# Trunk of a gated window-pooling layer and a latent-compressed attention layer

A Trainium2 kernel in Tile, and a series of changes to it. Each change is traced through the code, then its result is given.

The first layer forms most of its input projection with seven-product block matmuls, pools each group over a causal window, gates it and adds the result to the residual in `xr`. The second layer builds `xkv` (32 "a" tiles) and `xb` (32 "b" tiles), the latents, and sixteen gates kept in DRAM as `gates`, then runs attention in eight groups of two heads. Preparation pieces, leftover gates and the first output products stand in one list, `fill`; `fill_to` emits them between the `score_unit`, `exp_unit`, `pt_unit` and `pv_unit` calls by estimated time. A loop over `block[begin:]` then chains the PE, Activation and DVE instructions of that region in emitted order with `tc.add_manual_dep`. Weights pass through three `raw` slots and are split into high and low F32R parts on Activation and DVE.

## The inputs

The reference program's inputs, by name, type and shape:

~~~text
x: float32 [1, 512, 2048]
positions: int32 [1, 512]
a_norm_g: float32 [1, 2048]
a_w_in: float32 [1, 2048, 8192]
a_w_group: float32 [1, 4, 1024, 1024]
a_scale: float32 [1, 4096]
a_w_out: float32 [1, 4096, 2048]
kv_norm_g: float32 [2048]
kv_w_a: float32 [2048, 576]
kv_latent_g: float32 [512]
kv_w_b: float32 [512, 4096]
k_norm_g: float32 [192]
b_norm_g: float32 [1, 2048]
b_w_in: float32 [1, 2048, 2560]
b_q_latent_g: float32 [1, 512]
b_w_q_b: float32 [1, 512, 3072]
b_q_norm_g: float32 [1, 192]
b_w_out: float32 [1, 2048, 2048]
~~~

## The kernel

This version passes the check below.

~~~python
from contextlib import ExitStack
import concourse.bass as bass
import concourse.tile as tile
from concourse import mybir
from concourse._compat import with_exitstack
F32 = mybir.dt.float32
F32R = mybir.dt.float32r
I32 = mybir.dt.int32
AF = mybir.ActivationFunctionType
ALU = mybir.AluOpType
AX = mybir.AxisListType
P = 128
S = 512
D = 2048
KD = D // P
WA = 4096
NG = 4
WINS = (2, 4, 8, 16)
NH = 16
EPS = 1e-6
PAD = 16
C_GA = 0
C_ASC = C_GA + 16
C_GKV = C_ASC + 32
C_GB = C_GKV + 16
C_GKL = C_GB + 16
C_GQL = C_GKL + 4
C_GKN = C_GQL + 4
C_GQN = C_GKN + 1
C_GKR = C_GQN + 1
C_GQR = C_GKR + 64
C_INV = C_GQR + 64
C_RCNT = C_INV + 32
C_ID = C_RCNT + 16
C_END = C_ID + 128
AHEAD = 2.3
@with_exitstack
def trunk_kernel(
    ctx: ExitStack,
    tc: tile.TileContext,
    xT: bass.AP,
    pos: bass.AP,
    cst: bass.AP,
    awin: bass.AP,
    awg: bass.AP,
    awo: bass.AP,
    wkvc: bass.AP,
    wkvr: bass.AP,
    wkvb: bass.AP,
    bwin: bass.AP,
    wqb: bass.AP,
    bwo: bass.AP,
    outT: bass.AP,
):
    nc = tc.nc
    V, A, G, T = nc.vector, nc.scalar, nc.gpsimd, nc.tensor
    const = ctx.enter_context(tc.tile_pool(name="const", bufs=1))
    rpool = ctx.enter_context(tc.tile_pool(name="rpool", bufs=2))
    spool = ctx.enter_context(tc.tile_pool(name="spool", bufs=4))
    dpool = ctx.enter_context(tc.tile_pool(name="dpool", bufs=16, space=bass.MemoryType.DRAM))
    def xt(shape=(P, S), dt=F32):
        return xpool.tile(list(shape), dt, tag="x", name="xt")
    def qt(shape=(P, S)):
        return qpool.tile(list(shape), F32, tag="q", name="qt")
    def at(dt=F32R, shape=(P, S)):
        return apool.tile(list(shape), dt, tag="a", name="at")
    def bt(shape=(P, S), dt=F32R):
        return bpool.tile(list(shape), dt, tag="b", name="bt")
    ca = ExitStack()
    tp = [None]
    def tt_(n=S, dt=F32):
        return tp[0].tile([P, n], dt, tag="t", name="tt_")
    def mm():
        return ps.tile([P, S], F32, tag="mm", name="mm", bufs=3)
    def sc():
        return ps.tile([P, S], F32, tag="sc", name="sc", bufs=2)
    def tr():
        return ps.tile([P, S], F32, tag="tr", name="tr", bufs=2)
    def f(ap):
        return ap.bitcast(F32)
    def dram():
        return dpool.tile([P, S], F32, tag="scr", name="scr", bufs=64)
    cs = const.tile([P, C_END], F32, name="cs")
    nc.scalar.dma_start(cs, cst)
    ident = cs[:, C_ID:C_ID + P]
    ones = const.tile([P, P], F32, name="ones")
    V.memset(ones, 1.0)
    warm = const.tile([P, 1], F32, name="warm")
    A.activation(warm, ones[:, 0:1], AF.Copy, scale=1.0)
    wloads = []
    def load_w(src, n, parts=None):
        raw = wpool.tile([P, S], F32, tag="raw", name="raw")
        if parts is None:
            hi = wpool.tile([P, S], F32R, tag="whi", name="whi", bufs=4)
            lo = wpool.tile([P, S], F32R, tag="wlo", name="wlo", bufs=4)
        else:
            hi, lo = parts(), parts()
        wloads.append(nc.sync.dma_start(raw[:, :n], src).ins)
        A.copy(hi[:, :n], raw[:, :n])
        V.tensor_tensor(lo[:, :n], raw[:, :n], f(hi[:, :n]), ALU.subtract)
        return hi, lo
    def proj(w, nk, xs, m=P, acc=None):
        acc = acc or mm()
        c = S // m if m == P else 4
        for k0 in range(0, nk, c):
            hi, lo = load_w(w[:, k0 * m:(k0 + c) * m], c * m)
            for j in range(c):
                k = k0 + j
                mm3(acc[:m, :], hi[:, j * m:(j + 1) * m], lo[:, j * m:(j + 1) * m], xs[k],
                    k == 0, k == nk - 1)
        return acc
    def mm3(dst, wh, wl, x, first, last):
        xh, xl = x
        T.matmul(dst, wh, xh, start=first, stop=False)
        T.matmul(dst, wh, xl, start=False, stop=False)
        T.matmul(dst, wl, xh, start=False, stop=last)
    def split(src, hi, lo):
        return A.copy(hi, src), V.tensor_tensor(lo, src, f(hi), ALU.subtract)
    def gsplit(src, gcol, hi, lo):
        g = cs[:, gcol:gcol + 1]
        A.activation(hi, src, AF.Copy, scale=g)
        V.scalar_tensor_tensor(lo, src, g, f(hi), ALU.mult, ALU.subtract)
    def rsqrt(v, y, a, n):
        V.tensor_scalar(y.bitcast(I32), v.bitcast(I32), -0.5, float(0x5F3759DF), ALU.mult, ALU.add)
        V.tensor_scalar(v, v, -0.5, None, ALU.mult)
        for _ in range(3):
            V.tensor_tensor(a, y, y, ALU.mult)
            V.tensor_tensor(a, a, v, ALU.mult)
            V.scalar_tensor_tensor(y, a, 1.5, y, ALU.add, ALU.mult)
    def norm_r(acc, n, p=None):
        p = tr() if p is None else p
        T.matmul(p, ones, acc, start=True, stop=True)
        v, a = tt_(), tt_()
        r = rpool.tile([P, S], F32, tag="r", name="r")
        V.tensor_scalar(v, p, 1.0 / n, EPS, ALU.mult, ALU.add)
        rsqrt(v, r, a, S)
        return r
    post = const.tile([P, 4], I32, name="post")
    nc.scalar.dma_start(post, pos)
    tabs = {}
    def rope_tables():
        pf = const.tile([P, 4], F32, name="pf")
        V.tensor_copy(pf, post)
        half_pi = const.tile([P, 1], F32, name="half_pi")
        V.memset(half_pi, 1.5707963267948966)
        buf = tt_()[:, 0:256].rearrange("p (a t d) -> p a t d", a=2, t=4)
        ang, kk = buf[:, 0], buf[:, 1]
        sn = const.tile([P, 4, 32], F32, name="sn")
        cn = const.tile([P, 4, 32], F32, name="cn")
        for t in range(4):
            V.tensor_scalar(ang[:, t, :], cs[:, C_INV:C_INV + 32], pf[:, t:t + 1], None, ALU.mult)
        two_pi = 6.283185307179586
        c1, c2 = 6.28125, 254.0 / 131072.0
        c3 = two_pi - c1 - c2
        magic = 12582912.0
        for m in (4096.0, 1.0):
            V.tensor_scalar(kk, ang, 1.0 / (two_pi * m), magic, ALU.mult, ALU.add)
            V.tensor_scalar(kk, kk, magic, None, ALU.subtract)
            for c in (c1, c2, c3):
                V.scalar_tensor_tensor(ang, kk, -c * m, ang, ALU.mult, ALU.add)
        V.scalar_tensor_tensor(kk, ang, -1.0, ang, ALU.mult, ALU.max)
        A.activation(sn, ang, AF.Sin, scale=0.5)
        A.activation(cn, kk, AF.Sin, bias=half_pi, scale=-0.5)
        V.scalar_tensor_tensor(cn, cn, 2.0, sn, ALU.mult, ALU.mult)
        V.scalar_tensor_tensor(sn, sn, -2.0, sn, ALU.mult, ALU.mult)
        V.tensor_scalar(sn, sn, 1.0, None, ALU.add)
        tabs["cs"] = (sn, cn)
    def rope_gains(tcos, tsin, gc):
        cos, sin = tabs["cs"]
        g1 = cs[:, gc:gc + 32]
        g2 = cs[:, gc + 32:gc + 64]
        for t in range(4):
            V.tensor_tensor(tcos[:, t, 0:32], cos[:, t, :], g1, ALU.mult)
            V.tensor_tensor(tcos[:, t, 32:64], cos[:, t, :], g2, ALU.mult)
            V.scalar_tensor_tensor(tsin[:, t, 0:32], sin[:, t, :], -1.0, g2, ALU.mult, ALU.mult)
            V.tensor_tensor(tsin[:, t, 32:64], sin[:, t, :], g1, ALU.mult)
    H = 256
    NJ = KD // 2
    tile_ = dict(reuse_waits="tile")
    raws = [None] * (2 * WA // P)
    neg = set()
    ra = [None]
    def pool_tile(src, neg, w):
        up = tt_(PAD + S)
        G.memset(up[:, 0:PAD], 0.0)
        if len(src.shape) == 3:
            dst, r = (a.rearrange("p (h t) -> p h t", h=2) for a in (up[:, PAD:], ra[0]))
        else:
            dst, r = up[:, PAD:], ra[0]
        V.scalar_tensor_tensor(dst, src, -1.0 if neg else 1.0, r, ALU.mult, ALU.mult)
        prev, off = up, PAD
        m = 1
        while m < w:
            ext = w - 2 * m
            nw = S + ext
            nx = tt_(PAD + S)
            V.tensor_tensor(nx[:, 0:nw], prev[:, off - ext:off + S],
                            prev[:, off - ext - m:off + S - m], ALU.add)
            prev, off = nx, ext
            m *= 2
        s = prev
        V.scalar_tensor_tensor(s[:, 0:w - 1], s[:, 0:w - 1], float(w), cs[:, C_RCNT:C_RCNT + w - 1],
                               ALU.mult, ALU.mult)
        pl = tt_()
        V.scalar_tensor_tensor(pl, s[:, 0:S], 1.0 / w, up[:, PAD:], ALU.mult, ALU.subtract)
        return pl
    with ExitStack() as c1:
        xcp = {j: c1.enter_context(tc.tile_pool(name=f"xcp{j}", bufs=1, **tile_)) for j in (4, 2, 6, 5, 3, 1, 0, 7)}
        w7 = c1.enter_context(tc.tile_pool(name="w7", bufs=2, **tile_))
        ps7 = [c1.enter_context(tc.tile_pool(name=f"ps7{i}", bufs=1, space=bass.MemoryType.PSUM, **tile_))
               for i in range(2)]
        xh, xl = [None] * NJ, [None] * NJ
        def x_load(j):
            c = w7.tile([P, 8, H], F32, tag="raw", name="raw", bufs=3)
            nc.sync.dma_start(c[:, 2:8:5, :], xT[2 * j].rearrange("p (h t) -> p h t", h=2))
            return c
        def x_parts(j, c, hp):
            nc.sync.dma_start(c[:, 0:2, :], xT[2 * j + 1].rearrange("p (h t) -> p h t", h=2))
            hl = xcp[j].tile([P, 2, 7, H], F32R, tag="xc", name="xc")
            h, lo = hl[:, 0], hl[:, 1]
            xh[j], xl[j] = h, lo
            h12 = hp.tile([P, H], F32R, tag="h12", name="h12", bufs=NJ)
            l12 = hp.tile([P, H], F32R, tag="l12", name="l12", bufs=NJ)
            gsplit(c[:, 2, :], C_GA + 2 * j, h[:, 2, :], lo[:, 2, :])
            gsplit(c[:, 7, :], C_GA + 2 * j, h12, l12)
            gsplit(c[:, 0:2, :], C_GA + 2 * j + 1, h[:, 0:2, :], lo[:, 0:2, :])
            return h12, l12
        def x_sums(j, c):
            h, lo = xh[j], xl[j]
            for v, k in ((c[:, 2:8:5, :], 2 * j), (c[:, 0:2, :], 2 * j + 1)):
                A.activation(v, v, AF.Copy, scale=cs[:, C_GA + k:C_GA + k + 1])
            V.tensor_tensor(c[:, 3:5, :], c[:, 1:3, :], c[:, 7:8, :].broadcast_to([P, 2, H]), ALU.subtract)
            V.scalar_tensor_tensor(c[:, 5, :], c[:, 4, :], -1.0, c[:, 1, :], ALU.mult, ALU.subtract)
            V.scalar_tensor_tensor(c[:, 6, :], c[:, 5, :], -1.0, c[:, 0, :], ALU.mult, ALU.subtract)
            A.copy(h[:, 3:7, :], c[:, 3:7, :])
            V.tensor_tensor(lo[:, 3:7, :], c[:, 3:7, :], f(h[:, 3:7, :]), ALU.subtract)
        def w_combos(pair, q):
            c = w7.tile([P, 2, 8, P], F32, tag="raw", name="raw", bufs=3)
            for m in range(2):
                load = nc.sync.dma_start(c[:, :, 2 - 2 * m:4 - 2 * m, :],
                                         awin[2 * pair + m][:, q * S:(q + 1) * S].rearrange(
                                             "p (j k n) -> p j k n", j=2, k=2))
            loads.append(load.ins)
            V.tensor_tensor(c[:, :, 4:6, :], c[:, :, 0:1, :].broadcast_to([P, 2, 2, P]),
                            c[:, :, 1:3, :], ALU.add)
            G.tensor_tensor(c[:, :, 6, :], c[:, :, 4, :], c[:, :, 2, :], ALU.add)
            G.tensor_tensor(c[:, :, 7, :], c[:, :, 6, :], c[:, :, 3, :], ALU.add)
            hi = w7.tile([P, 2, 7, P], F32R, tag="hi", name="hi")
            lo = w7.tile([P, 2, 7, P], F32R, tag="lo", name="lo")
            A.copy(hi, c[:, :, 1:8, :])
            V.tensor_tensor(lo, c[:, :, 1:8, :], f(hi), ALU.subtract)
            return hi, lo
        loads = []
        def banks(n):
            return [ps7[n % 2].tile([P, 2, H], F32, tag=f"k{i}", name=f"k{i}") for i in range(4)]
        SEVEN = ((2, 0, 0, 0), (0, 6, 1, 0), (1, 2, 2, 0), (3, 4, 3, 0),
                 (5, 5, 0, 1), (6, 1, 1, 1), (4, 3, 2, 1))
        def seven(ks, w, j):
            hi, lo = w
            for wi, xi, b, h in SEVEN:
                dst = ks[b][:, h, :]
                first, last = j == 0 and h == 0, j == NJ - 1
                T.matmul(dst, hi[:, j % 2, wi, :], xh[j][:, xi, :], start=first, stop=False,
                         skip_group_check=True)
                T.matmul(dst, hi[:, j % 2, wi, :], xl[j][:, xi, :], start=False, stop=False,
                         skip_group_check=True)
                T.matmul(dst, lo[:, j % 2, wi, :], xh[j][:, xi, :], start=False, stop=last,
                         skip_group_check=True)
        def gather(ks, pair):
            e = epool.tile([P, 7, H], F32, tag="e", name="e")
            A.copy(e[:, 6, :], ks[2][:, 0, :])
            V.tensor_tensor(e[:, 0:2, :], e[:, 6:7, :].broadcast_to([P, 2, H]), ks[0], ALU.add)
            V.tensor_tensor(e[:, 2, :], e[:, 1, :], ks[2][:, 1, :], ALU.add)
            V.tensor_tensor(e[:, 3:6:2, :], e[:, 1:3, :], ks[3][:, 0:1, :].broadcast_to([P, 2, H]), ALU.add)
            V.tensor_tensor(e[:, 4:7:2, :], e[:, 2:4, :], ks[1], ALU.add)
            for i, v in enumerate((e[:, 0:7:6, :], e[:, 4:6, :])):
                o = 2 * pair + i
                raws[o] = dram()
                if i:
                    neg.add(o)
                if o < 8:
                    nc.sync.dma_start(raws[o], pool_tile(v, i == 1, WINS[0]))
                else:
                    nc.sync.dma_start(raws[o].rearrange("p (h t) -> p h t", h=2), v)
        accs = banks(1)
        with ExitStack() as c2:
            hp = c2.enter_context(tc.tile_pool(name="hp", bufs=2, **tile_))
            for j in range(NJ):
                c4 = ExitStack()
                if j == 0:
                    c4.enter_context(tc.high_priority())
                c = x_load(j)
                raw = hp.tile([P, 4, 2, P], F32, tag="hraw", name="hraw")
                hi = w7.tile([P, 4, 2, P], F32R, tag="hi", name="hi")
                lo = w7.tile([P, 4, 2, P], F32R, tag="lo", name="lo")
                parts = None
                for m in (0, 2):
                    for o in (m, m + 1):
                        nc.sync.dma_start(raw[:, o, :, :], awin[32 + o][:, 2 * j * P:2 * (j + 1) * P].rearrange(
                            "p (k n) -> p k n", k=2))
                    parts = parts or x_parts(j, c, hp)
                    split(raw[:, m:m + 2], hi[:, m:m + 2], lo[:, m:m + 2])
                h12, l12 = parts
                c4.close()
                x_sums(j, c)
                a, b = xh[j], xl[j]
                for o in range(4):
                    for dst, k, h, l in ((accs[o][:, 0, :], 0, a[:, 2, :], b[:, 2, :]),
                                         (accs[o][:, 1, :], 0, h12, l12),
                                         (accs[o], 1, a[:, 0:2, :], b[:, 0:2, :])):
                        first = j == 0 and h is not h12 and k == 0
                        T.matmul(dst, hi[:, o, k, :], h, start=first, stop=False, skip_group_check=True)
                        T.matmul(dst, hi[:, o, k, :], l, start=False, stop=False, skip_group_check=True)
                        T.matmul(dst, lo[:, o, k, :], h, start=False, stop=j == NJ - 1 and k == 1,
                                 skip_group_check=True)
        epool = c1.enter_context(tc.tile_pool(name="epool", bufs=2, **tile_))
        tp[0] = c1.enter_context(tc.tile_pool(name="tpool1", bufs=6, **tile_))
        for o in range(0, 4, 2):
            e = epool.tile([P, 7, H], F32, tag="e", name="e")
            for i in range(2):
                v = e[:, 2 * i:2 * i + 2, :]
                A.copy(v, accs[o + i])
                raws[32 + o + i] = dram()
                nc.sync.dma_start(raws[32 + o + i].rearrange("p (h t) -> p h t", h=2), v)
        sq = [tt_(), tt_()]
        def squares(k):
            e = epool.tile([P, 7, H], F32, tag="e", name="e")
            x = e.rearrange("p a t -> p (a t)")[:, 0:2 * S].rearrange("p (k t) -> p k t", k=2)
            nc.sync.dma_start(x, xT[k:k + 2].rearrange("k p t -> p k t"))
            for i in range(2):
                A.activation(x[:, i, :] if k else sq[i], x[:, i, :], AF.Square)
                if k:
                    V.tensor_tensor(sq[i], sq[i], x[:, i, :], ALU.add)
        for n, pair in enumerate((*range(18, 32), *range(16))):
            ks = banks(n)
            for q in range(NJ // 2):
                w = w_combos(pair, q)
                seven(ks, w, 2 * q)
                seven(ks, w, 2 * q + 1)
            if 0 < n < 9:
                squares(2 * n - 2)
            if n == 9:
                V.tensor_tensor(sq[0], sq[0], sq[1], ALU.add)
                p = ps7[0].tile([P, 2, H], F32, tag="k3", name="k3").rearrange("p h t -> p (h t)")
                ra[0] = norm_r(sq[0], D, p)
            gather(ks, pair)
    wpool = ctx.enter_context(tc.tile_pool(name="wpool", bufs=3, **tile_))
    apool = ctx.enter_context(tc.tile_pool(name="apool", bufs=32, **tile_))
    bpool = ctx.enter_context(tc.tile_pool(name="bpool", bufs=32, **tile_))
    xpool = ctx.enter_context(tc.tile_pool(name="xpool", bufs=11, **tile_))
    qpool = ctx.enter_context(tc.tile_pool(name="qpool", bufs=5, **tile_))
    tp[0] = ca.enter_context(tc.tile_pool(name="tpool2", bufs=6, **tile_))
    ps = ctx.enter_context(tc.tile_pool(name="ps", bufs=2, space=bass.MemoryType.PSUM, **tile_))
    xr = []
    def pooled_tile(g, o):
        x = tt_()
        if g:
            nc.sync.dma_start(x, raws[g * 8 + o])
        else:
            with tc.issue_after(loads[min(22 + o, 29) * (NJ // 2)]):
                nc.sync.dma_start(x, raws[g * 8 + o])
        if g:
            x = pool_tile(x, g * 8 + o in neg, WINS[g])
        hi, lo = at(), at()
        splits.append(split(x, hi, lo))
        return hi, lo
    def y_tile(g, o, pooled):
        z = tt_()
        nc.sync.dma_start(z, raws[32 + g * 8 + o])
        V.scalar_tensor_tensor(z, z, -1.0 if 32 + g * 8 + o in neg else 1.0, ra[0], ALU.mult, ALU.mult)
        A.activation(z, z, AF.Silu)
        acc2 = proj(awg[g, o], 8, pooled)
        c = C_ASC + g * 8 + o
        V.scalar_tensor_tensor(z, acc2, cs[:, c:c + 1], z, ALU.mult, ALU.mult)
        hi, lo = bt(), bt()
        split(z, hi, lo)
        return hi, lo
    splits = []
    with tc.high_priority():
        pooled = [pooled_tile(0, o) for o in range(8)]
    for g in range(NG):
        ys = []
        for o in range(8):
            with ExitStack() as c5:
                if g == 0 and o == 0:
                    for ins in splits[3]:
                        c5.enter_context(tc.issue_after(ins.ins))
                ys.append(y_tile(g, o, pooled))
        if g == 0:
            rope_tables()
        pooled = []
        for o in range(KD):
            first = len(wloads)
            acc = proj(awo[g, o], 8, ys)
            if g == 0:
                x = xt() if o < 11 else qt()
                with tc.issue_after(wloads[first]):
                    nc.sync.dma_start(x, xT[o])
                xr.append(x)
            V.tensor_tensor(xr[o], xr[o], acc, ALU.add)
            if g + 1 < NG and o % 2:
                pooled.append(pooled_tile(g + 1, o // 2))
    ca.close()
    tp[0] = ctx.enter_context(tc.tile_pool(name="tpool3", bufs=7, **tile_))
    xkv, xb, spill = [], [], []
    accs = [tt_(), tt_()]
    for k in range(KD):
        hi, lo = at(), at()
        gsplit(xr[k], C_GKV + k, hi, lo)
        xkv.append((hi, lo))
        hi, lo = bt(), bt()
        gsplit(xr[k], C_GB + k, hi, lo)
        xb.append((hi, lo))
        if k < 2:
            A.activation(accs[k], xr[k], AF.Square)
        else:
            sq = tt_()
            A.activation(sq, xr[k], AF.Square)
            V.tensor_tensor(accs[k % 2], accs[k % 2], sq, ALU.add)
        dsp = dpool.tile([P, S], F32, tag="dsp", name="dsp")
        nc.sync.dma_start(dsp, xr[k])
        spill.append(dsp)
    V.tensor_tensor(accs[0], accs[0], accs[1], ALU.add)
    rb = [None]
    def latent(w, o, xin, dst):
        acc = proj(w, KD, xin)
        if rb[0] is None:
            rb[0] = norm_r(accs[0], D)
        V.tensor_tensor(dst, acc, rb[0], ALU.mult)
    def latent_norm(lat, gcol):
        ac = tt_()
        A.activation(ac, lat[0], AF.Square)
        for o in range(1, 4):
            sq = tt_()
            A.activation(sq, lat[o], AF.Square)
            V.tensor_tensor(ac, ac, sq, ALU.add)
        r = norm_r(ac, 512)
        res = []
        for o in range(4):
            V.scalar_tensor_tensor(lat[o], lat[o], cs[:, gcol + o:gcol + o + 1], r, ALU.mult, ALU.mult)
            hi, lo = at(), at()
            split(lat[o], hi, lo)
            res.append((hi, lo))
        return res
    cl = []
    for o in range(4):
        c = xt()
        latent(wkvc[o], o, xkv, c)
        cl.append(c)
    acc = mm()
    for k0 in range(0, KD, 4):
        raw = wpool.tile([P, S], F32, tag="raw", name="raw")
        wk = wpool.tile([P, S], F32R, tag="whi", name="whi", bufs=4)
        nc.sync.dma_start(raw[:, 0:256], wkvr[:, k0 * 64:(k0 + 4) * 64])
        rv = raw[:, 0:256].rearrange("p (k m) -> p k m", k=4)
        wv = wk.rearrange("p (k m) -> p k m", k=4)
        A.copy(wv[:, :, 0:64], rv)
        V.tensor_tensor(wv[:, :, 64:128], rv, f(wv[:, :, 0:64]), ALU.subtract)
        for j in range(4):
            k = k0 + j
            xh, xl = xkv[k]
            if k:
                T.matmul(acc[0:64, :], wv[:, j, 0:64], xl, start=False, stop=False)
            T.matmul(acc, wv[:, j, :], xh, start=(k == 0), stop=(k == KD - 1))
            if k == 0:
                T.matmul(acc[0:64, :], wv[:, j, 0:64], xl, start=False, stop=False)
    krT = tt_()
    V.tensor_tensor(krT, acc, rb[0], ALU.mult)
    pk = tr()
    for t in range(4):
        T.transpose(pk[:, t * P:(t + 1) * P], krT[:, t * P:(t + 1) * P], ident)
    krb, ktb = tt_(), tt_()
    kr = krb[:, 0:256].rearrange("p (t d) -> p t d", t=4)
    krt = krb[:, 256:512].rearrange("p (t d) -> p t d", t=4)
    tcos = ktb[:, 0:256].rearrange("p (t d) -> p t d", t=4)
    tsin = ktb[:, 256:512].rearrange("p (t d) -> p t d", t=4)
    pkv = pk.rearrange("p (t d) -> p t d", t=4)
    A.copy(kr, pkv[:, :, 0:64])
    V.tensor_tensor(kr, pkv[:, :, 64:128], kr, ALU.add)
    kr2 = const.tile([P, 4], F32, name="kr2")
    for t in range(4):
        junk = spool.tile([P, 192], mybir.dt.bfloat16, tag="junk", name="junk", bufs=2)
        A.activation(junk[:, 0:64], kr[:, t, :], AF.Square, accum_out=kr2[:, t:t + 1])
    rope_gains(tcos, tsin, C_GKR)
    krr = const.tile([P, 4, 64], F32, name="krr")
    V.tensor_tensor(krr, kr, tcos, ALU.mult)
    V.tensor_tensor(krt[:, :, 0:32], kr[:, :, 32:64], tsin[:, :, 0:32], ALU.mult)
    V.tensor_tensor(krt[:, :, 32:64], kr[:, :, 0:32], tsin[:, :, 32:64], ALU.mult)
    V.tensor_tensor(krr, krr, krt, ALU.add)
    qcos = const.tile([P, 4, 64], F32, name="qcos")
    qsin = const.tile([P, 4, 64], F32, name="qsin")
    rope_gains(qcos, qsin, C_GQR)
    cn = latent_norm(cl, C_GKL)
    ql = []
    for o in range(4):
        c = xt()
        latent(bwin[o], o, xb, c)
        ql.append(c)
    qn = latent_norm(ql, C_GQL)
    gates = []
    def gate_unit(o):
        acc = proj(bwin[4 + o], KD, xb)
        z = tt_()
        V.tensor_tensor(z, acc, rb[0], ALU.mult)
        A.activation(z, z, AF.Silu)
        gd = dpool.tile([P, S], F32, tag="gd", name="gd")
        nc.sync.dma_start(gd, z)
        gates.append(gd)
    gqk = const.tile([P, 1], F32, name="gqk")
    V.tensor_tensor(gqk, cs[:, C_GKN:C_GKN + 1], cs[:, C_GQN:C_GQN + 1], ALU.mult)
    SC = 192.0 ** -0.5
    st, gated = {}, {}
    nhg = NH // 2
    def small(n=8, tag="sm", bufs=6):
        return spool.tile([P, n], F32, tag=tag, name=tag, bufs=bufs)
    def hg_begin(hg):
        d = {}
        d["kraw"] = [at(F32, (P, 2, 256)) for _ in range(2)]
        d["qraw"] = [None] * 4
        d["vh"] = [at(F32R, (P, 2, 256)) for _ in range(2)]
        d["vl"] = [at(F32R, (P, 2, 256)) for _ in range(2)]
        d["ssk"] = small(8, "ssk", 2)
        d["ssq"] = small(8, "ssq", 2)
        st[hg] = d
    def kv_part(hg, t, k, w):
        if t == 0 and k == 0:
            hg_begin(hg)
        d = st[hg]
        if k == 0:
            d["acc"] = mm()
        acc = d["acc"]
        tsl = slice(t * P, (t + 1) * P)
        hi, lo = w
        ch, cl_ = cn[k]
        T.matmul(acc, ch[:, tsl], hi, start=(k == 0), stop=False)
        T.matmul(acc, cl_[:, tsl], hi, start=False, stop=False)
        T.matmul(acc, ch[:, tsl], lo, start=False, stop=(k == 3))
        if k == 3:
            a, b = t // 2, t % 2
            split(acc[:, 256:512], d["vh"][a][:, b, :], d["vl"][a][:, b, :])
            A.copy(d["kraw"][a][:, b, :], acc[:, 0:256])
    def kv_squares(hg, t):
        d = st[hg]
        for h in range(2):
            junk = spool.tile([P, 192], mybir.dt.bfloat16, tag="junk", name="junk", bufs=2)
            A.activation(junk[:, 0:128], d["kraw"][t // 2][:, t % 2, h * P:(h + 1) * P], AF.Square,
                         accum_out=d["ssk"][:, 2 * t + h:2 * t + h + 1])
    def q_part(hg, t, k, w):
        d = st[hg]
        if k == 0:
            d["acc"] = mm()
        acc = d["acc"]
        tsl = slice(t * P, (t + 1) * P)
        hi, lo = w
        qh, ql_ = qn[k]
        T.matmul(acc[:, 0:384], qh[:, tsl], hi[:, 0:384], start=(k == 0), stop=False)
        T.matmul(acc[:, 0:384], ql_[:, tsl], hi[:, 0:384], start=False, stop=False)
        T.matmul(acc[:, 0:384], qh[:, tsl], lo[:, 0:384], start=False, stop=(k == 3))
        if k == 3:
            q = qt((P, 2, 192))
            d["qraw"][t] = q
            A.copy(q.rearrange("p h d -> p (h d)"), acc[:, 0:384])
            qrot_unit(hg, t)
    def q_squares(hg, t):
        d = st[hg]
        for h in range(2):
            junk = spool.tile([P, 192], mybir.dt.bfloat16, tag="junk", name="junk", bufs=2)
            A.activation(junk, d["qraw"][t][:, h, :], AF.Square, accum_out=d["ssq"][:, 2 * t + h:2 * t + h + 1])
    def kstats_unit(hg):
        d = st[hg]
        v, a, y = small(8, "sv", 2), small(8, "sa", 2), small(8, "sy", 2)
        for t in range(4):
            V.tensor_scalar(v[:, 2 * t:2 * t + 2], d["ssk"][:, 2 * t:2 * t + 2], kr2[:, t:t + 1], None, ALU.add)
        V.tensor_scalar(v, v, 1.0 / 192, EPS, ALU.mult, ALU.add)
        rsqrt(v, y, a, 8)
        d["yk"] = y
        for t in range(4):
            for h in range(2):
                c = 2 * t + h
                kk = d["kraw"][t // 2][:, t % 2, h * P:(h + 1) * P]
                V.tensor_scalar(kk, kk, y[:, c:c + 1], None, ALU.mult)
    def krot_unit(hg, h):
        d = st[hg]
        y = d["yk"]
        d.setdefault("krs", []).append(tt_())
        for t in range(4):
            c = 2 * t + h
            A.activation(d["krs"][h][:, t * P:(t + 1) * P].rearrange("p (a d) -> p a d", a=2),
                         krr[:, t:t + 1, :].broadcast_to([P, 2, 64]), AF.Copy, scale=y[:, c:c + 1])
    def qstats_unit(hg):
        d = st[hg]
        v, a, y = small(8, "qv", 2), small(8, "qa", 2), small(8, "qy", 2)
        V.tensor_scalar(v, d["ssq"], 1.0 / 192, EPS, ALU.mult, ALU.add)
        rsqrt(v, y, a, 8)
        V.tensor_scalar(y, y, SC, None, ALU.mult)
        d["rq"] = y
    def qrot_unit(hg, t):
        d = st[hg]
        if t == 0:
            d["qrot"], d["qt"] = tt_(), tt_()
        q = d["qraw"][t][:, :, 128:192]
        o = d["qrot"][:, t * P:(t + 1) * P].rearrange("p (h d) -> p h d", h=2)
        w = d["qt"][:, t * P:(t + 1) * P].rearrange("p (h d) -> p h d", h=2)
        cb = qcos[:, t:t + 1, :].broadcast_to([P, 2, 64])
        sb = qsin[:, t:t + 1, :].broadcast_to([P, 2, 64])
        G.tensor_tensor(o, q, cb, ALU.mult)
        G.tensor_tensor(w[:, :, 0:32], q[:, :, 32:64], sb[:, :, 0:32], ALU.mult)
        G.tensor_tensor(w[:, :, 32:64], q[:, :, 0:32], sb[:, :, 32:64], ALU.mult)
        G.tensor_tensor(o, o, w, ALU.add)
    def tr_unit(hg, u, h2=0):
        d = st[hg]
        if u == 2:
            d.setdefault("kr", [])
            for h in (h2,):
                p = tr()
                for t in range(4):
                    T.transpose(p[:, t * P:(t + 1) * P], d["krs"][h][:, t * P:(t + 1) * P], ident)
                if hg:
                    kh = bt()
                else:
                    kh = xt(dt=F32R) if h else rpool.tile([P, S], F32R, tag="r", name="kr0")
                kl = bt()
                split(p, kh, kl)
                d["kr"].append((kh, kl))
            return
        p = tr()
        for t in range(4):
            if u < 2:
                src = d["kraw"][t // 2][:, t % 2, u * P:(u + 1) * P]
            elif u < 5:
                src = d["qraw"][t][:, u - 3, 0:128]
            else:
                src = d["qrot"][:, t * P:(t + 1) * P]
            T.transpose(p[:, t * P:(t + 1) * P], src, ident)
        if u == 5:
            q0, q1 = bt(), bt()
            for h, q in enumerate((q0, q1)):
                src = p[h * 64:h * 64 + 64, :]
                A.copy(q[0:64, :], src)
                V.tensor_tensor(q[64:128, :], src, f(q[0:64, :]), ALU.subtract)
            d["qr"] = (q0, q1)
            return
        ft = at if hg == 0 and u in (0, 3) else bt
        hi, lo = ft(), ft()
        if u in (3, 4):
            A.activation(hi, p, AF.Copy, scale=gqk)
            V.scalar_tensor_tensor(lo, p, gqk, f(hi), ALU.mult, ALU.subtract)
        else:
            split(p, hi, lo)
        d[("T", u)] = (hi, lo)
    def score_unit(hg, h, i):
        d = st[hg]
        n = (i + 1) * P
        if i == 2:
            gt = d[("G", h)] = bt(dt=F32)
            nc.sync.dma_start(gt, gates[2 * hg + h])
        s = sc()
        kh, kl = d[("T", h)]
        krh, krl = d["kr"][h]
        qh, ql_ = d[("T", 3 + h)]
        qr = d["qr"][h]
        qs = slice(i * P, (i + 1) * P)
        ops = [(qh[:, qs], kh[:, 0:n]), (qh[:, qs], kl[:, 0:n]), (ql_[:, qs], kh[:, 0:n]),
               (qr[:, qs], krh[:, 0:n]), (qr[:, qs], krl[:, 0:n])]
        for j, (l, r) in enumerate(ops):
            T.matmul(s[:, 0:n], l, r, start=(j == 0), stop=(j == 4))
        V.memset(s[0:64, n - 64:n], -1e30)
        nm = small(1, "nm", 4)
        V.tensor_reduce(nm, s[:, 0:n], AX.X, ALU.max)
        rq = d["rq"][:, 2 * i + h:2 * i + h + 1]
        V.scalar_tensor_tensor(nm, nm, -1.0, rq, ALU.mult, ALU.mult)
        d[("P", h, i)] = s, nm, rq
    def exp_unit(hg, h, i):
        n = (i + 1) * P
        s, nm, rq = st[hg][("P", h, i)]
        pe = tt_()
        sm = small(1, "sm", 4)
        A.activation(pe[:, 0:n], s[:, 0:n], AF.Exp, bias=nm, scale=rq, accum_out=sm)
        st[hg][("P", h, i)] = pe, sm
    def scale_unit(hg, h, i):
        pe, sm = st[hg][("P", h, i)]
        n = (i + 1) * P
        V.reciprocal(sm, sm)
        V.tensor_scalar(pe[:, 0:n], pe[:, 0:n], sm, None, ALU.mult)
    def pt_unit(hg, h, i):
        d = st[hg]
        pe, _ = d.pop(("P", h, i))
        p = tr()
        for j in range(i + 1):
            T.transpose(p[:, j * P:(j + 1) * P], pe[:, j * P:(j + 1) * P], ident)
        if i % 2 == 0:
            nj = 1 if i == 0 else 2
            d["pth"] = [xt((P, 2, 256), F32R) for _ in range(nj)]
            d["ptl"] = [xt((P, 2, 256), F32R) for _ in range(nj)]
        c = (i % 2) * P
        for a in range((i + 2) // 2):
            nb = min(2, i + 1 - 2 * a)
            src = p[:, 2 * a * P:(2 * a + nb) * P].rearrange("p (j q) -> p j q", j=nb)
            split(src, d["pth"][a][:, 0:nb, c:c + P], d["ptl"][a][:, 0:nb, c:c + P])
    def pv_unit(hg, h, pr):
        d = st[hg]
        if pr == 0:
            d["ov"] = ps.tile([P, S], F32, tag="ov", name="ov", bufs=1)
        ov = d["ov"]
        js = range(2 * pr + 2)
        for j in js:
            c0 = P if j == 2 * pr + 1 else 0
            dst = ov[:, pr * 256 + c0:pr * 256 + 256]
            ph = d["pth"][j // 2][:, j % 2, c0:256]
            pl = d["ptl"][j // 2][:, j % 2, c0:256]
            vh = d["vh"][j // 2][:, j % 2, h * P:(h + 1) * P]
            vl = d["vl"][j // 2][:, j % 2, h * P:(h + 1) * P]
            last = j == js[-1]
            T.matmul(dst, vh, ph, start=(j == 0), stop=False)
            T.matmul(dst, vh, pl, start=False, stop=False)
            T.matmul(dst, vl, ph, start=False, stop=last)
        if pr == 1:
            gt = d.pop(("G", h))
            V.tensor_tensor(gt, ov, gt, ALU.mult)
            gated[2 * hg + h] = gt
            if hg < nhg - 1:
                nc.sync.dma_start(gates[2 * hg + h], gt)
    def prep_items(hg, nxt, mid=()):
        def piece(us, fn, *a, w=None):
            return us, w, fn, a
        def k(t, i):
            return piece(0.69, kv_part, hg, t, i, w=(wkvb[hg, :, i * 512:(i + 1) * 512], 512))
        def q(t, i):
            return piece(0.53, q_part, hg, t, i, w=(wqb[hg, :, i * 384:(i + 1) * 384], 384))
        def tr_(u, *a):
            return piece(0.45, tr_unit, hg, u, *a)
        kq = lambda t: piece(0, kv_squares, hg, t)
        qq = lambda t: piece(0, q_squares, hg, t)
        kr = lambda h: piece(0, krot_unit, hg, h)
        first = [k(0, i) for i in range(4)]
        for t in range(1, 4):
            first += [k(t, 0), k(t, 1), kq(t - 1), k(t, 2), k(t, 3)]
        end = hg == nhg - 1
        first += mid
        if end:
            first += ld(0, 1, 2, 3)
        first += [q(0, 0), q(0, 1), kq(3), q(0, 2), q(0, 3), piece(0, kstats_unit, hg),
                  q(1, 0), q(1, 1), qq(0), q(1, 2), q(1, 3), kr(0), tr_(0), qq(1), tr_(1),
                  q(2, 0), q(2, 1), kr(1)] + (og(0) if end else []) + [
                  q(2, 2), tr_(2, 0), q(2, 3), tr_(2, 1)] + (og(1) + ld(4, 5) if end else []) + [
                  q(3, 0), qq(2), q(3, 1)] + (og(2) + ld(6, 7) if end else []) + [
                  q(3, 2), q(3, 3)] + (og(3) if end else [])
        return (first + nxt[:2] + [qq(3), piece(0, qstats_unit, hg), tr_(3)] + nxt[2:3] + [tr_(4)] +
                nxt[3:4] + [tr_(5)] + nxt[4:])
    ogs = [None] * NH
    def og_load(h):
        nt = at if h < 8 else bt
        assert h in gated
        lo = nt()
        nc.sync.dma_start(f(lo), gates[h])
        ogs[h] = lo
    def og_unit(h):
        nt = at if h < 8 else bt
        hi, lo = nt(), ogs[h] if h < 14 else nt()
        split(f(lo) if h < 14 else gated[h], hi, lo)
        ogs[h] = (hi, lo)
    first3 = {}
    def out_unit(o, k0, n):
        if k0 == 0:
            first3[o] = mm() if o < 3 else sc()
        hi, lo = load_w(bwo[o, :, k0 * P:(k0 + n) * P], n * P)
        for j in range(n):
            mm3(first3[o], hi[:, j * P:(j + 1) * P], lo[:, j * P:(j + 1) * P], ogs[k0 + j],
                k0 + j == 0, k0 + j == NH - 1)
    def out_store(o, acc):
        x = xt()
        nc.sync.dma_start(x, spill[o])
        V.tensor_tensor(x, x, acc, ALU.add)
        nc.sync.dma_start(outT[o], x)
    def gate_part(o, k, w):
        if k == 0:
            st["gate"] = mm()
        acc = st["gate"]
        hi, lo = w
        for j in range(4):
            mm3(acc, hi[:, j * P:(j + 1) * P], lo[:, j * P:(j + 1) * P], xb[4 * k + j], k + j == 0, k == 3 and j == 3)
        if k == 3:
            z = tt_()
            V.tensor_tensor(z, acc, rb[0], ALU.mult)
            A.activation(z, z, AF.Silu)
            gd = dpool.tile([P, S], F32, tag="gd", name="gd")
            nc.sync.dma_start(gd, z)
            gates.append(gd)
    def gate_items(o):
        return [(2.73, (bwin[4 + o][:, k * S:(k + 1) * S], S), gate_part, (o, k)) for k in range(4)]
    def out_part(o, k0, n, w):
        if k0 == 0:
            first3[o] = mm()
        hi, lo = w
        for j in range(n):
            mm3(first3[o], hi[:, j * P:(j + 1) * P], lo[:, j * P:(j + 1) * P], ogs[k0 + j], k0 + j == 0, False)
    NO = 3
    def ld(*hs):
        return [(0, None, og_load, (h,)) for h in hs]
    def og(*hs):
        return [(0, None, og_unit, (h,)) for h in hs]
    def part(o, k0, n):
        return [(0.69 * n, (bwo[o, :, k0 * P:(k0 + n) * P], n * P), out_part, (o, k0, n))]
    tail = (part(0, 0, 4) + part(1, 0, 4) + og(4, 5) + part(2, 0, 4) + og(6, 7) + ld(8, 9) + part(0, 4, 4) +
            ld(10, 11) + part(1, 4, 4) + og(8) + part(2, 4, 4) + og(9, 10) + ld(12, 13) + og(11) +
            part(0, 8, 4) + part(1, 8, 4) + og(12) + part(2, 8, 4) + og(13) +
            part(0, 12, 2) + part(1, 12, 2) + part(2, 12, 2))
    for o in range(14):
        gate_unit(o)
    fill = tail
    for hg in reversed(range(1, nhg)):
        fill = prep_items(hg, fill)
    fill = prep_items(0, fill, gate_items(14) + gate_items(15))
    keys, last = [], {}
    for n, (_, w, fn, a) in enumerate(fill):
        if w is not None:
            key = (fn, a[0], a[2]) if fn in (kv_part, q_part) else (fn,) + a
            if key not in last:
                keys.append((key, w))
            last[key] = n
    due, use = {}, {}
    for n, (_, w, fn, a) in enumerate(fill):
        if w is not None:
            use.setdefault((fn, a[0], a[2]) if fn in (kv_part, q_part) else (fn,) + a, n)
    for m, (key, w) in enumerate(keys):
        n = last[keys[m - 4][0]] if m >= 4 else -1
        assert n < use[key]
        due.setdefault(n, []).append((key, w))
    parts = {}
    def split_due(n):
        for key, w in due.get(n, ()):
            parts[key] = load_w(*w)
    block = nc.cur_bb.bb.instructions
    begin = len(block)
    split_due(-1)
    pos, done = 0, 0.0
    def fill_to(us):
        nonlocal pos, done
        while pos < len(fill) and done + fill[pos][0] / 2 <= us:
            t, w, fn, a = fill[pos]
            if w is None:
                fn(*a)
            else:
                key = (fn, a[0], a[2]) if fn in (kv_part, q_part) else (fn,) + a
                fn(*a, parts[key])
            split_due(pos)
            done += t
            pos += 1
    base, c = [], 0.0
    for t, _, fn, a in fill:
        c += t
        if fn is tr_unit and a[1] == 5:
            base.append(c + AHEAD)
    base.append(c)
    SLOT, MAIN = 12.2 / 8, (0.99, 2.0, 1.09, 2.03)
    fill_to(base[0])
    seq = [(hg, h, i) for hg in range(nhg) for h in range(2) for i in range(4)]
    for m in range(len(seq) + 2):
        now = seq[m] if m < len(seq) else None
        if now:
            hg, h, i = now
            each = (base[hg + 1] - base[hg]) / 8
            at_ = base[hg] + each * (4 * h + i) + sum(SLOT - MAIN[j] for j in range(i))
            share = each + SLOT - MAIN[i]
            score_unit(*now)
        if m >= 2 and seq[m - 2][2] % 2:
            pv_unit(*seq[m - 2][:2], seq[m - 2][2] // 2)
        if now:
            fill_to(at_ + share * 0.35)
            exp_unit(*now)
        if 1 <= m <= len(seq):
            pt_unit(*seq[m - 1])
        if now:
            fill_to(at_ + share * 0.7)
            scale_unit(*now)
            fill_to(at_ + share)
    fill_to(c + 99)
    prev = {}
    for ins in block[begin:]:
        e = ins.engine
        if e in (mybir.EngineType.PE, mybir.EngineType.Activation, mybir.EngineType.DVE):
            if e in prev:
                tc.add_manual_dep(ins, prev[e].name, mybir.DependencyInfo(
                    mybir.DependencyClass.NoSync, mybir.DependencyReason.DATA), reason="order of the pieces")
            prev[e] = ins
    og_unit(14)
    og_unit(15)
    for o in range(NO, NO + 2):
        for k0, n in ((0, 4), (4, 4), (8, 4), (12, 2)):
            out_unit(o, k0, n)
    for o in range(NO + 2):
        out_unit(o, 14, 2)
    for o in range(KD):
        out_store(o, first3[o] if o < NO + 2 else proj(bwo[o], KD, ogs))
def _layout(inp):
    import numpy as np
    def a(n):
        return np.asarray(inp[n])
    def tiles(w, m=P):
        k, n = w.shape
        return np.ascontiguousarray(
            w.reshape(k // P, P, n // m, m).transpose(2, 1, 0, 3)).reshape(n // m, P, -1)
    f32 = np.float32
    d = {}
    d["xT"] = np.ascontiguousarray(a("x")[0].T).reshape(KD, P, S)
    d["pos"] = np.ascontiguousarray(a("positions")[0].reshape(4, P).T)
    inv = (10000.0 ** (-np.arange(0, 64, 2) / 64.0)).astype(f32)
    rc = (1.0 / np.arange(1, 17)).astype(f32)
    def cols(v):
        return v.reshape(-1, P).T
    def rep(v):
        return np.broadcast_to(v[None, :], (P, v.shape[0]))
    kn, qn = a("k_norm_g"), a("b_q_norm_g")[0]
    d["cst"] = np.ascontiguousarray(np.concatenate([
        cols(a("a_norm_g")[0]), cols(a("a_scale")[0]), cols(a("kv_norm_g")), cols(a("b_norm_g")[0]),
        cols(a("kv_latent_g")), cols(a("b_q_latent_g")[0]), cols(kn[:128]), cols(qn[:128]),
        rep(kn[128:]), rep(qn[128:]), rep(inv), rep(rc), np.eye(P, dtype=f32)], axis=1))
    d["awin"] = tiles(a("a_w_in")[0])
    d["awg"] = np.stack([tiles(a("a_w_group")[0, g]) for g in range(NG)])
    wo = a("a_w_out")[0]
    d["awo"] = np.stack([tiles(wo[g * 1024:(g + 1) * 1024]) for g in range(NG)])
    kva = a("kv_w_a")
    d["wkvc"] = tiles(kva[:, :512])
    d["wkvr"] = tiles(np.ascontiguousarray(kva[:, 512:]), 64)[0]
    kvb = a("kv_w_b").reshape(512, 8, 2, 2, 128).transpose(0, 1, 3, 2, 4).reshape(512, 8 * 512)
    d["wkvb"] = tiles(np.ascontiguousarray(kvb), 512)
    d["bwin"] = tiles(a("b_w_in")[0])
    d["wqb"] = tiles(a("b_w_q_b")[0], 384)
    d["bwo"] = tiles(a("b_w_out")[0])
    return d
def kernel(**inputs):
    import numpy as np
    import concourse.bacc as bacc
    from concourse.bass_utils import run_bass_kernel_spmd
    arrays = _layout(inputs)
    nc = bacc.Bacc("TRN2", target_bir_lowering=False, num_devices=1)
    args = [nc.dram_tensor(n, v.shape, mybir.dt.from_np(v.dtype), kind="ExternalInput").ap()
            for n, v in arrays.items()]
    args.append(nc.dram_tensor("outT", (KD, P, S), F32, kind="ExternalOutput").ap())
    with tile.TileContext(nc, schedule_with_timeline_sim=True) as tc:
        trunk_kernel(tc, *args)
    r = run_bass_kernel_spmd(nc, [arrays], core_ids=[0])
    got = r.results[0]["outT"].reshape(D, S)
    return np.ascontiguousarray(got.T)[None]
~~~

## The check

Each version is built for the chip and then run in the instruction-level simulator with its race detector on. The run must end, and the outputs must be finite and agree with the reference within bounds. A version can fail by a data race (a PSUM bank conflict among them), a semaphore race, a deadlock, NaN or inf, wrong values, a read of memory that it has not written, or a refusal by the build. The simulator fills memory that was never written with NaN and refuses most reads of bytes that still belong to an earlier tile. Tile gives a tile its slot at its first write; tiles of one tag take their slots in the order in which the code first writes them, while other ready work may be reordered; a deadlock over slots is found when the kernel is built.

## Change 1, to the kernel above

This one passes the check and is taken as given; some later changes start from it.

~~~diff
--- before.py
+++ after.py
@@ -33,7 +33,7 @@
 C_RCNT = C_INV + 32
 C_ID = C_RCNT + 16
 C_END = C_ID + 128
-AHEAD = 2.3
+AHEAD = 1.6
 @with_exitstack
 def trunk_kernel(
     ctx: ExitStack,
@@ -717,8 +717,9 @@
         if pr == 1:
             gt = d.pop(("G", h))
             V.tensor_tensor(gt, ov, gt, ALU.mult)
-            gated[2 * hg + h] = gt
-            if hg < nhg - 1:
+            if hg == nhg - 1:
+                gated[2 * hg + h] = gt
+            else:
                 nc.sync.dma_start(gates[2 * hg + h], gt)
     def prep_items(hg, nxt, mid=()):
         def piece(us, fn, *a, w=None):
@@ -735,29 +736,26 @@
         first = [k(0, i) for i in range(4)]
         for t in range(1, 4):
             first += [k(t, 0), k(t, 1), kq(t - 1), k(t, 2), k(t, 3)]
-        end = hg == nhg - 1
         first += mid
-        if end:
-            first += ld(0, 1, 2, 3)
         first += [q(0, 0), q(0, 1), kq(3), q(0, 2), q(0, 3), piece(0, kstats_unit, hg),
                   q(1, 0), q(1, 1), qq(0), q(1, 2), q(1, 3), kr(0), tr_(0), qq(1), tr_(1),
-                  q(2, 0), q(2, 1), kr(1)] + (og(0) if end else []) + [
-                  q(2, 2), tr_(2, 0), q(2, 3), tr_(2, 1)] + (og(1) + ld(4, 5) if end else []) + [
-                  q(3, 0), qq(2), q(3, 1)] + (og(2) + ld(6, 7) if end else []) + [
-                  q(3, 2), q(3, 3)] + (og(3) if end else [])
-        return (first + nxt[:2] + [qq(3), piece(0, qstats_unit, hg), tr_(3)] + nxt[2:3] + [tr_(4)] +
-                nxt[3:4] + [tr_(5)] + nxt[4:])
+                  q(2, 0), q(2, 1), kr(1), q(2, 2), tr_(2, 0), q(2, 3), tr_(2, 1),
+                  q(3, 0), qq(2), q(3, 1), q(3, 2), q(3, 3)]
+        last = [qq(3), piece(0, qstats_unit, hg), tr_(3), nxt[2:3], tr_(4), nxt[3:4], tr_(5)]
+        flat = []
+        for x in last:
+            flat += x if isinstance(x, list) else [x]
+        return first + nxt[:2] + flat + nxt[4:]
     ogs = [None] * NH
-    def og_load(h):
-        nt = at if h < 8 else bt
-        assert h in gated
-        lo = nt()
-        nc.sync.dma_start(f(lo), gates[h])
-        ogs[h] = lo
     def og_unit(h):
         nt = at if h < 8 else bt
-        hi, lo = nt(), ogs[h] if h < 14 else nt()
-        split(f(lo) if h < 14 else gated[h], hi, lo)
+        hi, lo = nt(), nt()
+        if h < 14:
+            x = tt_()
+            nc.sync.dma_start(x, gates[h])
+        else:
+            x = gated[h]
+        split(x, hi, lo)
         ogs[h] = (hi, lo)
     first3 = {}
     def out_unit(o, k0, n):
@@ -795,16 +793,10 @@
         for j in range(n):
             mm3(first3[o], hi[:, j * P:(j + 1) * P], lo[:, j * P:(j + 1) * P], ogs[k0 + j], k0 + j == 0, False)
     NO = 3
-    def ld(*hs):
-        return [(0, None, og_load, (h,)) for h in hs]
-    def og(*hs):
-        return [(0, None, og_unit, (h,)) for h in hs]
-    def part(o, k0, n):
-        return [(0.69 * n, (bwo[o, :, k0 * P:(k0 + n) * P], n * P), out_part, (o, k0, n))]
-    tail = (part(0, 0, 4) + part(1, 0, 4) + og(4, 5) + part(2, 0, 4) + og(6, 7) + ld(8, 9) + part(0, 4, 4) +
-            ld(10, 11) + part(1, 4, 4) + og(8) + part(2, 4, 4) + og(9, 10) + ld(12, 13) + og(11) +
-            part(0, 8, 4) + part(1, 8, 4) + og(12) + part(2, 8, 4) + og(13) +
-            part(0, 12, 2) + part(1, 12, 2) + part(2, 12, 2))
+    tail = []
+    for k0, n in ((0, 4), (4, 4), (8, 4), (12, 2)):
+        tail += [(0, None, og_unit, (h,)) for h in range(k0, k0 + n)]
+        tail += [(0.69 * n, (bwo[o, :, k0 * P:(k0 + n) * P], n * P), out_part, (o, k0, n)) for o in range(NO)]
     for o in range(14):
         gate_unit(o)
     fill = tail
~~~

## Change 2, on top of change 1

This one passes the check and is taken as given; a later change starts from it.

~~~diff
--- before.py
+++ after.py
@@ -33,7 +33,7 @@
 C_RCNT = C_INV + 32
 C_ID = C_RCNT + 16
 C_END = C_ID + 128
-AHEAD = 1.6
+AHEAD = 2.3
 @with_exitstack
 def trunk_kernel(
     ctx: ExitStack,
@@ -717,9 +717,8 @@
         if pr == 1:
             gt = d.pop(("G", h))
             V.tensor_tensor(gt, ov, gt, ALU.mult)
-            if hg == nhg - 1:
-                gated[2 * hg + h] = gt
-            else:
+            gated[2 * hg + h] = gt
+            if hg < nhg - 1:
                 nc.sync.dma_start(gates[2 * hg + h], gt)
     def prep_items(hg, nxt, mid=()):
         def piece(us, fn, *a, w=None):
~~~

## Change 3, to the kernel above

~~~diff
--- before.py
+++ after.py
@@ -33,7 +33,7 @@
 C_RCNT = C_INV + 32
 C_ID = C_RCNT + 16
 C_END = C_ID + 128
-AHEAD = 2.3
+AHEAD = 1.6
 @with_exitstack
 def trunk_kernel(
     ctx: ExitStack,
~~~

The change lowers AHEAD from 2.3 to 1.6, so each group's scoring units are emitted earlier relative to the pieces in fill. Two things are to be checked: whether score_unit runs only after qstats_unit and all tr_unit calls of its group have been emitted, and whether the "a" and "b" slots that og_load takes are freed by work emitted ahead of their first write.

`base[hg]` is the running time through the piece with `a[1] == 5`, plus `AHEAD`. That `tr_(5)` is the last of its group's pieces, behind `qstats_unit` and every other `tr_unit`. `fill_to` emits it once its limit reaches the piece's end minus 0.225. Group 0 has `fill_to(base[0])`; for the others, slot (hg-1, 1, 3) fills to `base[hg]` + 6.10 - 6.11, which is 1.59 past that end. All operands of `score_unit` are emitted first.

`og_load(0)` stands 8.28 past group 6's `tr_(5)`. Slot (6, 0, 0) ends at 5.31, so `pv_unit(5, 1, 1)` is already out, and `cn` was last read by `k(3, 3)`. From there on the "a" count stays below the sum of 8 of `qn`, 8 of `vh` and `vl` for groups 6 and 7, 8 `lo` and 3 `hi`, 27 of 32. `og_load(8)` stands 2.76 past group 7's `tr_(5)`, beyond 1.59, so group 6's scores are all emitted. In "b" that leaves 14 tiles of group 7, two gate tiles and 12 for heads 8 to 13: 28 of 32.

Verdict: it passes the check.

Result: the version passed the check.

## Change 4, on top of change 1

~~~diff
--- before.py
+++ after.py
@@ -802,7 +802,7 @@
     fill = tail
     for hg in reversed(range(1, nhg)):
         fill = prep_items(hg, fill)
-    fill = prep_items(0, fill, gate_items(14) + gate_items(15))
+    fill = gate_items(13) + prep_items(0, gate_items(14) + gate_items(15) + fill)
     keys, last = [], {}
     for n, (_, w, fn, a) in enumerate(fill):
         if w is not None:
~~~

The change puts gate_items(13) at the head of fill and moves the pieces of gates 14 and 15 from mid into the list that follows group 0's preparation. Two things are to be checked: whether the append order leaves head h's gate at gates[h], and whether the "b" slots tr_unit needs in group 0 are free of xb before any later gate_part must read it.

`for o in range(14)` already runs `gate_unit(13)`, so `gates` has 14 entries when `fill` begins. `gate_part(13, 3)` appends a second copy at index 14, and gates 14 and 15 land at 15 and 16. Head 14 would read gate 13, a wrong value. Values exist only once the kernel runs, while slots are settled at the build, so the other place is met first.

The 16 pairs of `xb` fill all 32 "b" slots, each last read by `gate_part(15, k)`. `tr_(1)` of group 0 lies in `first`, ahead of `nxt`, where gate 14 begins. Its `split` issues `A.copy(hi, src)` into a `bt()` and needs one of those slots. Gate 14's four weights are loaded after `q(3, 0)` to `q(3, 3)`, and `tc.add_manual_dep` chains their `A.copy(hi[:, :n], raw[:, :n])` behind the blocked copy. Three loads fill the three `raw` slots unread; the fourth waits. Gate 14's matmuls lack weights, PE order keeps gate 15 behind them, no `xb` slot is released, and the circle closes.

Verdict: it deadlocks.

Result: the version deadlocked.

~~~text
DeadlockException: Deadlock detected!
Tile raw_14455 (needed by I-14458, InstDMACopy from kernel.py::98) is waiting for a slot of tag 'raw' (without tag= or offset=, a tile's tag is its name) of pool 'wpool' (bufs=3); all of that tag's slots are held by raw_14418, raw_14431, raw_14440.
Tile bt_14368 (needed by I-14370, InstTensorCopy from kernel.py::118) is waiting for a slot of tag 'b' of pool 'bpool' (bufs=32); all of that tag's slots are held by bt_11940, bt_11941, bt_11951, bt_11952, bt_11962, bt_11963, bt_11975, bt_11976, bt_11988, bt_11989, bt_12001, bt_12002, bt_12014, bt_12015, bt_12027, bt_12028, bt_12040, bt_12041, bt_12053, bt_12054, bt_12066, bt_12067, bt_12079, bt_12080, bt_12092, bt_12093, bt_12105, bt_12106, bt_12118, bt_12119, bt_12131, bt_12132.
[cut]
~~~

## Change 5, on top of change 2

~~~diff
--- before.py
+++ after.py
@@ -33,7 +33,7 @@
 C_RCNT = C_INV + 32
 C_ID = C_RCNT + 16
 C_END = C_ID + 128
-AHEAD = 2.3
+AHEAD = 1.6
 @with_exitstack
 def trunk_kernel(
     ctx: ExitStack,
~~~

The change lowers AHEAD from 2.3 to 1.6, starting each group's scoring earlier against fill while pv_unit still records every product in gated. Two things are to be checked: whether everything score_unit reads from st[hg] has been produced when its group begins, and whether the new interleaving lets each first write of a "t" or "b" tile find a slot freed by earlier work.

`score_unit` reads `("T", h)`, `"kr"`, `("T", 3 + h)`, `"qr"` and `"rq"`, written by `tr_unit` and `qstats_unit`; `tr_(5)` is emitted last of these. `base[hg]` is the end of that piece plus 1.6, and `fill_to` takes it at its end minus 0.225. Four slots sum `SLOT - MAIN[j]` to 6.10 - 6.11, so the group before fills to 1.59 past the end; group 0 fills to `base[0]`. Every entry exists when its group begins.

In "t", `exp_unit` meets at most two `krs`, `qrot`, `qt` and the previous `pe`; its own `pe` makes six of seven. An `og_unit` load meets one `pe` and perhaps `qrot`, and its `x` ends at the next `split`. In "b", gates 14 and 15 stand in `mid`, so `xb` is finished before `tr_(1)`. A later group needs 14 tiles, and its `tr_(0)` lies 12.52 past the earlier `tr_(5)`, so only two groups overlap: 28 plus one gate tile. The tail holds 14 + 2 + 12 = 28 of 32. `gated` adds no reader for heads below 14.

Verdict: it passes the check.

Result: the version passed the check.

## Change 6, on top of change 1

~~~diff
--- before.py
+++ after.py
@@ -736,7 +736,6 @@
         first = [k(0, i) for i in range(4)]
         for t in range(1, 4):
             first += [k(t, 0), k(t, 1), kq(t - 1), k(t, 2), k(t, 3)]
-        first += mid
         first += [q(0, 0), q(0, 1), kq(3), q(0, 2), q(0, 3), piece(0, kstats_unit, hg),
                   q(1, 0), q(1, 1), qq(0), q(1, 2), q(1, 3), kr(0), tr_(0), qq(1), tr_(1),
                   q(2, 0), q(2, 1), kr(1), q(2, 2), tr_(2, 0), q(2, 3), tr_(2, 1),
@@ -797,12 +796,12 @@
     for k0, n in ((0, 4), (4, 4), (8, 4), (12, 2)):
         tail += [(0, None, og_unit, (h,)) for h in range(k0, k0 + n)]
         tail += [(0.69 * n, (bwo[o, :, k0 * P:(k0 + n) * P], n * P), out_part, (o, k0, n)) for o in range(NO)]
-    for o in range(14):
+    for o in range(13):
         gate_unit(o)
     fill = tail
     for hg in reversed(range(1, nhg)):
         fill = prep_items(hg, fill)
-    fill = prep_items(0, fill, gate_items(14) + gate_items(15))
+    fill = gate_items(13) + prep_items(0, gate_items(14) + gate_items(15) + fill)
     keys, last = [], {}
     for n, (_, w, fn, a) in enumerate(fill):
         if w is not None:
~~~

The change cuts the gate_unit loop to 13, puts gate_items(13) at the head of fill, moves gates 14 and 15 behind group 0's `q(3, 3)`, and stops inserting mid. Two things are to be checked: whether gates still receives its sixteen entries in head order, and whether tr_unit's "b" tiles in group 0 can get slots while xb has gate_part reads still to come.

`for o in range(13)` appends entries 0 to 12, and `gate_part(13, 3)`, at the head of `fill`, appends index 13. The slices `nxt[:2]`, `nxt[2:3]`, `nxt[3:4]` and `nxt[4:]` keep gate 14's four pieces ahead of gate 15's, so these append 14 and 15. `gates` has sixteen entries in head order; that place holds.

`xb` is 16 pairs, hence all 32 "b" slots, and `gate_part(15, k)` is the last reader of `xb[4 * k + j]`. In group 0, `tr_(1)` sits in `first`; gate 14 starts only behind `q(3, 3)`. `tr_(1)` takes `bt()` tiles, so its `A.copy(hi, src)` needs a slot of `xb`. The weights of gate 14 are keyed four behind the q weights and load after `q(3, 0)` to `q(3, 3)`. Their Activation copies are chained by `tc.add_manual_dep` after the waiting copy. Three loaded `raw` tiles keep all three slots, so the fourth load cannot start. With no split weights gate 14 cannot multiply, gate 15 follows it in PE order, and `xb` keeps 32 of 32 slots: the copy and the gates wait on each other.

Verdict: it deadlocks.

Result: the version deadlocked.

~~~text
DeadlockException: Deadlock detected!
Tile raw_14377 (needed by I-14380, InstDMACopy from kernel.py::98) is waiting for a slot of tag 'raw' (without tag= or offset=, a tile's tag is its name) of pool 'wpool' (bufs=3); all of that tag's slots are held by raw_14340, raw_14353, raw_14362.
Tile bt_14290 (needed by I-14292, InstTensorCopy from kernel.py::118) is waiting for a slot of tag 'b' of pool 'bpool' (bufs=32); all of that tag's slots are held by bt_11940, bt_11941, bt_11951, bt_11952, bt_11962, bt_11963, bt_11975, bt_11976, bt_11988, bt_11989, bt_12001, bt_12002, bt_12014, bt_12015, bt_12027, bt_12028, bt_12040, bt_12041, bt_12053, bt_12054, bt_12066, bt_12067, bt_12079, bt_12080, bt_12092, bt_12093, bt_12105, bt_12106, bt_12118, bt_12119, bt_12131, bt_12132.
[cut]
~~~
